# Third row buffer for the expert outputs, with reordered load and store issue and extra warm-up matmuls at the start of the expert phase

A Trainium2 kernel in raw Bass, reviewed for correctness before it was run.

## The reference

~~~python
import math
import jax, jax.numpy as jnp
from jax import lax
import numpy as np
D_MODEL = 1024
BATCH = 1
SEQ = 128
DEPTH = 1
DEC_BATCH = 1
DEC_SEQ = 512
PAST_LEN = 128
GRID_W = 64
N_HEADS = 8
QK_DIM = 64
V_DIM = 2 * QK_DIM
QK_COLS = N_HEADS * 2 * QK_DIM
V_COLS = N_HEADS * V_DIM
AXIS_DIM = QK_DIM // 2
ROPE_BASE = 10000.0
CONV_W = D_MODEL
CONV_K = 3
N_GROUPS = 4
EXPERTS_PER_GROUP = 4
N_EXPERTS = N_GROUPS * EXPERTS_PER_GROUP
TOP_K = 2
D_EXPERT = 512
Q_BLOCK = 128
IN_COLS = 3 * CONV_W + 2 * QK_COLS + V_COLS + 2 * D_MODEL
EPS = 1e-6
kernel_name = "hybrid_diffusion_conv_diffattn_hmoe_step"
def rms_norm(x, g):
    xf = x.astype(jnp.float32)
    xf = xf * lax.rsqrt(jnp.mean(xf * xf, axis=-1, keepdims=True) + EPS)
    return xf.astype(x.dtype) * g
def short_conv3(u, w):
    up = jnp.pad(u, ((0, 0), (1, 1), (0, 0)))
    return w[0] * up[:, :-2] + w[1] * up[:, 1:-1] + w[2] * up[:, 2:]
def axial_rope(x):
    n_tok = x.shape[1]
    rows = n_tok // GRID_W
    pos_row = jnp.repeat(jnp.arange(rows, dtype=jnp.float32), GRID_W)
    pos_col = jnp.tile(jnp.arange(GRID_W, dtype=jnp.float32), rows)
    inv_freq = 1.0 / (ROPE_BASE ** (jnp.arange(0, AXIS_DIM, 2, dtype=jnp.float32) / AXIS_DIM))
    half = AXIS_DIM // 2
    def rot(xa, pos):
        ang = pos[:, None] * inv_freq[None, :]
        cos = jnp.cos(ang)[None, :, None, None, :].astype(xa.dtype)
        sin = jnp.sin(ang)[None, :, None, None, :].astype(xa.dtype)
        x1, x2 = xa[..., :half], xa[..., half:]
        return jnp.concatenate([x1 * cos - x2 * sin, x1 * sin + x2 * cos], axis=-1)
    return jnp.concatenate([rot(x[..., :AXIS_DIM], pos_row), rot(x[..., AXIS_DIM:], pos_col)], axis=-1)
def diff_attention(q, k, v, lam):
    b, lq = q.shape[0], q.shape[1]
    nblk = lq // Q_BLOCK
    scale = 1.0 / math.sqrt(QK_DIM)
    qb = q.reshape(b, nblk, Q_BLOCK, N_HEADS, 2, QK_DIM).transpose(1, 0, 2, 3, 4, 5)
    def one_block(qblk):
        s = jnp.einsum('bqhcd,bkhcd->bchqk', qblk, k).astype(jnp.float32) * scale
        p = jax.nn.softmax(s, axis=-1)
        a = p[:, 0] - lam * p[:, 1]
        return jnp.einsum('bhqk,bkhv->bqhv', a.astype(v.dtype), v)
    o = lax.map(one_block, qb)
    return o.transpose(1, 0, 2, 3, 4).reshape(b, lq, N_HEADS, V_DIM)
def hier_moe(h, w_grp, b_grp, w_exp, b_exp, w1, w3, w2):
    shp = h.shape
    t = h.reshape(-1, shp[-1])
    g_logit = (t @ w_grp + b_grp).astype(jnp.float32)
    g_prob = jax.nn.softmax(g_logit, axis=-1)
    _, g_idx = lax.top_k(g_logit, 1)
    g_p = jnp.take_along_axis(g_prob, g_idx, axis=-1)
    e_logit = (t @ w_exp + b_exp).astype(jnp.float32).reshape(-1, N_GROUPS, EXPERTS_PER_GROUP)
    e_sel = jnp.take_along_axis(e_logit, g_idx[:, :, None], axis=1)[:, 0]
    top_v, top_i = lax.top_k(e_sel, TOP_K)
    w_top = jax.nn.softmax(top_v, axis=-1) * g_p
    expert_id = g_idx * EXPERTS_PER_GROUP + top_i
    combine = jnp.sum(jax.nn.one_hot(expert_id, N_EXPERTS, dtype=jnp.float32) * w_top[..., None], axis=1)
    combine = combine.astype(t.dtype)
    y = jnp.zeros_like(t)
    for e in range(N_EXPERTS):
        he = jax.nn.silu(t @ w1[e]) * (t @ w3[e])
        y = y + combine[:, e:e + 1] * (he @ w2[e])
    return y.reshape(shp)
def layer_forward(x, mod, is_latent, ctx_k, ctx_v, lam, lam_init,
                  norm1_g, w_in, conv_w, w_conv_out, q_norm_g, k_norm_g, subln_g,
                  w_attn_out, w_o, norm2_g, w_grp, b_grp, w_exp, b_exp, w1, w3, w2):
    b, l = x.shape[0], x.shape[1]
    shift1, scale1, gate1, shift2, scale2, gate2 = jnp.split(mod, 6, axis=-1)
    h = rms_norm(x, norm1_g) * (1 + scale1) + shift1
    z = h @ w_in
    sizes = [CONV_W, CONV_W, CONV_W, QK_COLS, QK_COLS, V_COLS, D_MODEL]
    idx = list(np.cumsum(sizes))
    cb, cc, cx, q, k, v, gc, ga = jnp.split(z, idx, axis=-1)
    y_conv = (cb * short_conv3(cc * cx, conv_w)) @ w_conv_out
    q = rms_norm(q.reshape(b, l, N_HEADS, 2, QK_DIM), q_norm_g)
    k = rms_norm(k.reshape(b, l, N_HEADS, 2, QK_DIM), k_norm_g)
    v = v.reshape(b, l, N_HEADS, V_DIM)
    if is_latent:
        q = axial_rope(q)
        k_lat = axial_rope(k)
        k_all = jnp.concatenate([k_lat, ctx_k], axis=1)
        v_all = jnp.concatenate([v, ctx_v], axis=1)
    else:
        k_all, v_all = k, v
    o = diff_attention(q, k_all, v_all, lam)
    o = rms_norm(o, subln_g) * (1.0 - lam_init)
    y_attn = o.reshape(b, l, V_COLS) @ w_attn_out
    mixed = jax.nn.sigmoid(gc) * y_conv + jax.nn.sigmoid(ga) * y_attn
    x = x + gate1 * (mixed @ w_o)
    h2 = rms_norm(x, norm2_g) * (1 + scale2) + shift2
    x = x + gate2 * hier_moe(h2, w_grp, b_grp, w_exp, b_exp, w1, w3, w2)
    return x, k, v
def setup_inputs(seed: int = 0) -> dict:
    key = jax.random.key(seed)
    ks = jax.random.split(key, 32)
    f32 = jnp.float32
    def nrm(k, shape, scale=1.0):
        return jax.random.normal(k, shape, f32) * scale
    d = D_MODEL
    return {
        "x_prompt": nrm(ks[0], (BATCH, SEQ, d)),
        "x_sample": nrm(ks[1], (DEC_BATCH, DEC_SEQ, d)),
        "cache_k": nrm(ks[2], (DEC_BATCH, DEPTH, PAST_LEN, N_HEADS, 2, QK_DIM)),
        "cache_v": nrm(ks[3], (DEC_BATCH, DEPTH, PAST_LEN, N_HEADS, V_DIM)),
        "c": nrm(ks[4], (DEC_BATCH, d)),
        "c_ctx": nrm(ks[5], (d,)),
        "w_ada": nrm(ks[6], (DEPTH, d, 6 * d), d ** -0.5),
        "b_ada": nrm(ks[7], (DEPTH, 6 * d), 0.02),
        "norm1_g": 1.0 + nrm(ks[8], (DEPTH, d), 0.02),
        "w_in": nrm(ks[9], (DEPTH, d, IN_COLS), d ** -0.5),
        "conv_w": nrm(ks[10], (DEPTH, CONV_K, CONV_W), CONV_K ** -0.5),
        "w_conv_out": nrm(ks[11], (DEPTH, CONV_W, d), CONV_W ** -0.5),
        "q_norm_g": 1.0 + nrm(ks[12], (DEPTH, QK_DIM), 0.02),
        "k_norm_g": 1.0 + nrm(ks[13], (DEPTH, QK_DIM), 0.02),
        "lambda_q1": nrm(ks[14], (DEPTH, QK_DIM), 0.1),
        "lambda_k1": nrm(ks[15], (DEPTH, QK_DIM), 0.1),
        "lambda_q2": nrm(ks[16], (DEPTH, QK_DIM), 0.1),
        "lambda_k2": nrm(ks[17], (DEPTH, QK_DIM), 0.1),
        "subln_g": 1.0 + nrm(ks[18], (DEPTH, V_DIM), 0.02),
        "w_attn_out": nrm(ks[19], (DEPTH, V_COLS, d), V_COLS ** -0.5),
        "w_o": nrm(ks[20], (DEPTH, d, d), d ** -0.5),
        "norm2_g": 1.0 + nrm(ks[21], (DEPTH, d), 0.02),
        "w_grp": nrm(ks[22], (DEPTH, d, N_GROUPS), d ** -0.5),
        "b_grp": nrm(ks[23], (DEPTH, N_GROUPS), 0.01),
        "w_exp": nrm(ks[24], (DEPTH, d, N_EXPERTS), d ** -0.5),
        "b_exp": nrm(ks[25], (DEPTH, N_EXPERTS), 0.01),
        "w1": nrm(ks[26], (DEPTH, N_EXPERTS, d, D_EXPERT), d ** -0.5),
        "w3": nrm(ks[27], (DEPTH, N_EXPERTS, d, D_EXPERT), d ** -0.5),
        "w2": nrm(ks[28], (DEPTH, N_EXPERTS, D_EXPERT, d), D_EXPERT ** -0.5),
    }
def reference(x_prompt, x_sample, cache_k, cache_v, c, c_ctx,
              w_ada, b_ada, norm1_g, w_in, conv_w, w_conv_out, q_norm_g, k_norm_g,
              lambda_q1, lambda_k1, lambda_q2, lambda_k2, subln_g, w_attn_out, w_o,
              norm2_g, w_grp, b_grp, w_exp, b_exp, w1, w3, w2):
    xp = x_prompt
    xs = x_sample
    new_k_list = []
    new_v_list = []
    for l in range(DEPTH):
        lam_init = 0.8 - 0.6 * math.exp(-0.3 * l)
        lam = (jnp.exp(jnp.sum((lambda_q1[l] * lambda_k1[l]).astype(jnp.float32)))
               - jnp.exp(jnp.sum((lambda_q2[l] * lambda_k2[l]).astype(jnp.float32)))
               + lam_init)
        mod_ctx = (jax.nn.silu(c_ctx) @ w_ada[l] + b_ada[l])[None, None, :]
        mod_lat = (jax.nn.silu(c) @ w_ada[l] + b_ada[l])[:, None, :]
        shared = (norm1_g[l], w_in[l], conv_w[l], w_conv_out[l], q_norm_g[l], k_norm_g[l],
                  subln_g[l], w_attn_out[l], w_o[l], norm2_g[l], w_grp[l], b_grp[l],
                  w_exp[l], b_exp[l], w1[l], w3[l], w2[l])
        xp, k_ctx, v_ctx = layer_forward(xp, mod_ctx, False, None, None, lam, lam_init, *shared)
        new_k_list.append(k_ctx)
        new_v_list.append(v_ctx)
        xs, _, _ = layer_forward(xs, mod_lat, True, cache_k[:, l], cache_v[:, l], lam, lam_init, *shared)
    new_k = jnp.stack(new_k_list, axis=1)
    new_v = jnp.stack(new_v_list, axis=1)
    return (xp, xs, new_k, new_v)
_drawn_inputs = setup_inputs
def setup_inputs(seed=0):
    import zlib
    import numpy as np
    out = dict(_drawn_inputs(seed))
    spreads = {}
    factors = {'q_norm_g': 6.288,
     'k_norm_g': 2.826,
     'lambda_q1': 8.0,
     'lambda_q2': 4.457,
     'lambda_k2': 3.253,
     'subln_g': 13.319,
     'b_grp': 15.51,
     'b_exp': 14.283,
     'cache_k': 8.0,
     'cache_v': 8.0,
     'norm2_g': 3.943}
    for name, (base, spread) in spreads.items():
        noise = np.random.default_rng([zlib.crc32(name.encode()), seed]).standard_normal(out[name].shape)
        drawn = base * np.exp(spread * noise) if base else spread * noise
        out[name] = __import__('jax').numpy.asarray(drawn.astype(out[name].dtype))
    for name, factor in factors.items():
        out[name] = (out[name] * factor).astype(out[name].dtype)
    return out
~~~

## The kernel before

This version passed the check below.

Parts that the change does not touch are left out, as marked.

~~~python
import math
from contextlib import ExitStack
import numpy as np
import concourse.bass as bass
from concourse import mybir
P = 128
D = 1024
N_LAT = 512
N_CTX = 128
T = N_LAT + N_CTX
NT = T // P
CTX = NT - 1
KT = D // P
HEADS = 8
QK = 64
GROUP_HEADS = 4
GROUPS = HEADS // GROUP_HEADS
GW = GROUP_HEADS * P
KEYS = T
KCOLS = KEYS + N_CTX
EXPERTS = 16
EGROUPS = 4
PER_GROUP = EXPERTS // EGROUPS
FF = 512
SLOTS = 128
SLOT_BITS = 7
CHUNKS = T // SLOTS
CH = 4096
PAIR_ROWS = 1024
PAIRS_ALL = 2 * PAIR_ROWS
W_SLOTS = 4
ACT_TILES = 3
LANE = 64
ADA_LANE = 32
ADA_LANES = 4
ADA_STEPS = KT * 2 // ADA_LANES
LAST_PAIR = 5
ADA_PAIRS = [(0, 2), (1, 3), (4, 5), (6, 7), (8, 9), (10, 11)]
EPS = 1e-6
LAM_INIT = 0.8 - 0.6 * math.exp(0.0)
SM_SCALE = 1.0 / math.sqrt(QK)
BIG = 1e30
COL = {}
for _name, _n in (("b_ada", 48), ("g1", 8), ("g2", 8), ("conv", 24), ("subln", 1), ("cT", 16), ("tokid", NT)):
    COL[_name] = (sum(n for _, n in COL.values()), _n)
COLS = sum(n for _, n in COL.values())
ROW = {}
for _name, _n in (("qg", 64), ("kg", 64), ("lam", 256), ("b_route", 20), ("desc", 4), ("ebase", 16)):
    ROW[_name] = (sum(n for _, n in ROW.values()), _n)
ROWS = sum(n for _, n in ROW.values())
TIME = (0, 3, 1, 4, 2)
PAIR_TILES = ((3, 1), (4, 2))
PAIR_OFFSET = (64, 192)
V_AT = (0, 1, 2, 3, 5)
Q, K, V_ROUND = range(3)
# ... lines 56 to 59 left out
START_BANK = {("xT", 1): 0, ("xT", 0): 2, ("xT", 3): 4, ("ada", 0): 6, ("adaT", 0): 7, ("xT", 2): 0, ("xT", 5): 2, ("xT", 4): 4, ("ada", 1): 6,
              ("adaT", 1): 6, ("xT", 7): 2, ("xT", 6): 4, ("qk", 0): 0, ("prod", (0, 0, "p1")): 1, ("prod", (0, 1, "p1")): 7,
              **{("prod", (0, 0, name)): bank for name, bank in (("p6", 2), ("p7", 3), ("p5", 4), ("p2", 5), ("p3", 6), ("p4", 0))}}
START_EMPTIED = [("ada", 0), ("adaT", 0), ("xT", 1), ("xT", 0), ("xT", 3), ("xT", 2), ("ada", 1), ("adaT", 1), ("xT", 5), ("xT", 4), ("xT", 7), ("xT", 6),
                 ("prod", (0, 0, "p1")), ("prod", (0, 1, "p1")), ("qk", 0)]
LATER_PARTS = ("p6", "p7", "p5", "p2", "p3", "p4")
FEATURES = [("cc", 0), ("cx", 0), ("cb", 0), ("cc", 1), ("cx", 1), ("cb", 1), ("gc", 0), ("gc", 1), ("cv", 0), ("cv", 1), ("ga", 0), ("ga", 1),
            ("at", 0), ("at", 1)]
FCHUNK = {name: j for j, name in enumerate(FEATURES)}
FJOBS = 2 * len(FEATURES)
PRODUCTS = ("p1", "p6", "p7", "p5", "p2", "p3", "p4")
BANKS = 6
HALF = T // 2
QUARTER = T // 4
ROUND_LOADS = 16 * 3 * GROUPS // 2
O_SLOT, LATE_SLOT = (2, 0), (1, 3)
EARLIER = (32, 32, 0, 0, 0, 0, 32, 32, 0)
DEEP = "p4"
PARTS = (("p1", "p6"), ("p7", "p5"), ("p2", "p3", "p4"))
FILLS = []
# ... lines 80 to 85 left out
FILL = {fill: n for n, fill in enumerate(FILLS)}
FC, FEV = {}, {}
# ... lines 88 to 101 left out
CTX_AT = 0
ITEMS = GROUP_HEADS * (NT - 1) + 1
# ... lines 104 to 108 left out
WIDE = 2
# ... lines 110 to 162 left out
JOBS = psum_jobs()
INDEX = {(kind, n): j for j, (kind, n, _) in enumerate(JOBS)}
EMPTIED = [None] * len(JOBS)
# ... lines 166 to 180 left out
FREED_BY = [sorted({max(i for i in range(j) if bank in banks_of(i)) for bank in banks_of(j) if any(bank in banks_of(i) for i in range(j))})
            for j in range(len(JOBS))]
RULES = 5
PAIRS = 4
EMPTY = 1024
COUPLES = EXPERTS // 2
QUADS = COUPLES // 2
WHOLE = COUPLES - 2
TILES = COUPLES + QUADS
TABLE = TILES + EXPERTS * CHUNKS
TOKEN_TILES = [col for t in range(COUPLES) for col in ((t,) if t % 2 else (t, COUPLES + t // 2))]
XG = 3
# ... lines 193 to 209 left out
HOMES = 9
LOADS = [name for t in range(COUPLES) for name in matrices(t)]
HELD_BY = dict(zip(LOADS[HOMES:], freed_in_order()))
HOME = {}
# ... lines 214 to 224 left out
EARLY_ROWS, LATE_ROWS = 64, 32
ADDS = sum(2 if t < WHOLE else 1 for t in range(COUPLES)) + sum(len(half_lanes(j)) for j in range(QUADS))
def build(nc, io):
    f32, i32, u32 = mybir.dt.float32, mybir.dt.int32, mybir.dt.uint32
    ALU, ACT, AX = mybir.AluOpType, mybir.ActivationFunctionType, mybir.AxisListType.X
    mult, add, sub = ALU.mult, ALU.add, ALU.subtract
    with ExitStack() as ctx:
        def sb(name, cols, dt=f32, rows=P):
            return ctx.enter_context(nc.sbuf_tensor(name, [rows, cols], dt))
        def sem(name):
            return ctx.enter_context(nc.semaphore(name))
# ... lines 236 to 277 left out
        psum = ctx.enter_context(nc.psum_tensor("psum", [P, 4096], f32))
        def psum_at(off):
            return psum[:, off:off + 512]
        Z = 10240
# ... lines 282 to 325 left out
        masks = at(Z + 15412, 2 * NT * EXPERTS).rearrange("p (i j e) -> p i j e", i=NT, j=2)
        rank = at(Z + 15572, 2 * NT)
        counts, over, scan, scan2 = at(Z + 15680, 16), at(Z + 15696, 16), at(Z + 15712, 32), at(Z + 15744, 32)
        key, sorted_at, room = at(Z + 16768, 16), at(Z + 16784, 16), at(Z + 16800, 16)
# ... lines 330 to 339 left out
        hot_homes = [hots[:, 512:768], ropeS[:, 0:256], ropeS[:, 256:512], ropeC[:, 256:512], at(Z + 3584, 2 * SLOTS)]
        slot_hot = [home.rearrange("p (j s) -> p j s", j=2) for home in hot_homes]
        wide_hot = [at(off, 4 * TABLE).rearrange("p (j e) -> p j e", j=2)
                    for off in (Z + 15776, Z + 15776 + 4 * TABLE, Z, Z + 4 * TABLE, Z + 3072)]
        first_looked = at(Z + 1152, 2 * CTX * EXPERTS).rearrange("p (n e) -> p n e", e=EXPERTS)
        first_at, first_past = at(Z + 1280, 2 * CTX), at(Z + 1288, 2 * CTX)
        first_hot = at(Z + 2048, 2 * CTX * SLOTS).rearrange("p (n s) -> p n s", s=SLOTS)
        pair_hot = at(Z + 16512, NT * 2 * TILES).rearrange("p (i j e) -> p i j e", i=NT, j=2)
        xg = [at(1024 * b, 1024) for b in range(XG)]
        xgT_half = at(3072, 1024).rearrange("p (k s) -> p k s", k=KT)
        xgT = at(4096, 1024).rearrange("p (k s) -> p k s", k=KT)
        sg, hh = at(Z + 4096, 512), at(Z + 4608, 512)
        sg_half, hh_half = ropeS[:, 0:512], hots[:, 0:512]
        hhT = at(Z + 16384, 512).rearrange("p (k s) -> p k s", k=4)
        hhT_half = at(Z + 16896, 512).rearrange("p (k s) -> p k s", k=4)
        gated = [at(Z + 9216, 1024), at(9216, 1024)]
        gate2 = at(Z + 14336, 2048).rearrange("p (v n) -> p v n", v=2)
        acc = x_sb[:, 4 * D:5 * D]
        slot = [ring[:, CH * s:CH * (s + 1)] for s in range(W_SLOTS)]
        raw_slot = [slot[j].rearrange("p (k n) -> p k n", k=KT) for j in range(2)]
        sum_slot = [slot[2 + j].rearrange("p (s k n) -> p s k n", s=4, k=4) for j in range(2)]
        o_slot = [slot[2].rearrange("p (k n) -> p k n", k=KT), slot[0].rearrange("p (k n) -> p k n", k=KT)]
        late_slot = [slot[1].rearrange("p (k n) -> p k n", k=KT), slot[3].rearrange("p (k n) -> p k n", k=KT)]
        homes = (slot[2], slot[0], at(5120, CH), x_sb[:, 0:CH], at(Z + 10240, CH), at(Z + 5120, CH), slot[1], slot[3], at(Z, CH))
        wide_home = [home.rearrange("p (k n) -> p k n", k=KT) for home in homes]
        down_home = [home.rearrange("p (k n) -> p k n", k=4) for home in homes]
        pair = [psum[:, 1024 * j:1024 * (j + 1)] for j in range(PAIRS)]
        table_psum, first_psum = psum[:, 3584:3584 + TILES], psum[:, 3616:3617]
        wide_psum = psum[:, 2560:2560 + 2 * TABLE]
        count_psum = [psum[:, 2816 + 16 * n:2832 + 16 * n] for n in range(2)]
        shifted_psum = psum[:, 3840:3904]
# ... lines 371 to 373 left out
        def row(name):
            return rows[:, ROW[name][0]:ROW[name][0] + ROW[name][1]]
        rows_dram, h2_dram = io["rows_scratch"], io["h2_scratch"]
        def chunk_src(name):
            kind, n = name
            w = {"ada": io["w_ada"], "in": io["w_in"], "conv": io["w_conv_out"], "attn": io["w_attn_out"], "o": io["w_o"]}[kind]
            return w[:, 512 * n:512 * (n + 1)].rearrange("(k p) n -> p k n", p=P)
        def up_src(w, e):
# ... lines 382 to 442 left out
        block = ctx.enter_context(nc.Block())
        def emptied(eng, j):
            who, count = EMPTIED[j]
            eng.wait_ge(s_emptied[who], count)
        def job_done(eng, kind, n):
            eng.wait_ge(s_job, INDEX[(kind, n)] + 1)
        def job_psum(kind, n):
            bank = 512 * job_bank(INDEX[(kind, n)])
# ... lines 451 to 466 left out
        def kept_count(z):
            return 4 * (z // NT) + z % NT
        def kept(tile):
            return v_sb[:, V_AT[tile], :]
        def more_chunks(eng, body):
# ... lines 472 to 481 left out
        def _(sp):
            sp.dma_start(cols[:, :], io["cols"]).then_inc(s_cols, 16)
            sp.dma_start(x_sb[:, 0:4 * D].rearrange("p (i n) -> p i n", i=4), io["x_sample"].rearrange("(i p) n -> p i n", p=P)).then_inc(s_x, 16)
            sp.dma_start(x_sb[:, 4 * D:], io["x_prompt"]).then_inc(s_x, 16)
            first_q = chunk_src(("in", 6))
            def load_early(p):
# ... lines 488 to 496 left out
            sp.dma_start(raw_slot[0][:, 4:KT, :], first_q[:, 4:KT, :]).then_inc(s_raw[0], 16)
            sp.dma_start(rows[:, :], io["rows"].to_broadcast([P, ROWS])).then_inc(s_rows, 16)
            table = io["rope"].rearrange("p (s i d) -> p s i d", s=2, i=4)
            placed = ropet.rearrange("p (s i d) -> p s i d", s=2, i=4)
# ... lines 501 to 512 left out
            load_round(0, K)
            sp.dma_start(rwts[:, :], io["w_route"]).then_inc(s_rwts, 16)
            job_done(sp, "xT", 6)
            load_pair(2)
# ... lines 517 to 523 left out
            load_round(1, Q)
            sp.wait_ge(s_vprod, len(PRODUCTS))
            load_round(1, K)
            job_done(sp, "prod", (3, 1, "p4"))
# ... lines 528 to 530 left out
            def load_feature(j):
# ... lines 532 to 536 left out
                elif j == 1:
                    sp.wait_ge(s_vprod, len(PRODUCTS) * GROUPS)
                else:
                    sp.wait_ge(s_fp, chunk_done(j - 2))
# ... lines 541 to 548 left out
            for s in range(2):
                for v in range(2):
                    mod_row(mod2[:, s, v, :], 2 * (s + 1) + v).then_inc(s_m2rows, 16)
            sp.dma_start(x_sb[:, 0:4 * D].rearrange("p (i n) -> p i n", i=4), io["x_sample"].rearrange("(i p) n -> p i n", p=P)).then_inc(s_xback, 16)
            sp.dma_start(x_sb[:, 4 * D:], io["x_prompt"]).then_inc(s_xback, 16)
            sp.wait_ge(s_fp, chunk_done(FCHUNK[("at", 0)]))
            for n in range(2):
# ... lines 556 to 572 left out
            def load(part, which, t, e):
                name = (part, which, t)
                if name in HELD_BY:
                    last_use(HELD_BY[name])
                u = HOME[name]
                if part == "down":
                    sp.dma_start(down_home[u], down_src(e)).then_inc(s_expert[u], 16)
                else:
                    sp.dma_start(wide_home[u], up_src(io["w1"] if part == "gate" else io["w3"], e)).then_inc(s_expert[u], 16)
            for i in range(NT - 1):
                sp.wait_ge(s_x2, 2 * i + 2)
                sp.dma_start(io["y_sample"][P * i:P * (i + 1), :], x_sb[:, D * i:D * (i + 1)]).then_inc(s_outx, 16)
                sp.wait_ge(s_h2, i + 1)
                sp.dma_start(h2_dram[P * i:P * (i + 1), :], h2[:, i, :]).then_inc(s_h2out, 16)
            sp.wait_ge(s_order, 1)
            a, b = expert_at(COUPLES - 1), expert_at(COUPLES)
            load("gate", "a", 0, a)
            job_done(sp, "wo", 2 * NT - 1)
            load("gate", "b", 0, b)
            sp.wait_ge(s_xg[0], 16)
            load("up", "a", 0, a)
            sp.wait_ge(s_outx, 16 * CTX)
            load("up", "b", 0, b)
            sp.wait_ge(s_x2, 2 * NT)
            sp.wait_ge(s_last_scaled, 1)
            load("down", "a", 0, a)
            sp.wait_ge(s_h2out, 16 * CTX)
            load("down", "b", 0, b)
            a, b = expert_at(COUPLES - 2), expert_at(COUPLES + 1)
            sp.wait_ge(s_late, 1)
            load("gate", "a", 1, a)
            load("gate", "b", 1, b)
            sp.wait_ge(s_wtable, NT)
            load("up", "a", 1, a)
            load("up", "b", 1, b)
# ... lines 608 to 613 left out
            def more(r, c, k):
                sp.wait_ge(s_d, k * 2 + 2 * TILES)
                e = sp.value_load(meta[0:1, bass.ds(r + 48, 1)], min_val=0, max_val=EXPERTS - 1)
                for j, w in enumerate((io["w1"], io["w3"])):
                    sp.dma_start(wide_home[j], up_src(w, e)).then_inc(s_ofw, 16)
                sp.dma_start(down_home[2], down_src(e)).then_inc(s_ofw, 16)
            more_chunks(sp, more)
            job = sp.value_load(meta[0:1, 32:33], min_val=0, max_val=EXPERTS * CHUNKS)
            sp.wait_ge(s_outx, 16 * CTX)
            sp.wait_ge(s_last_outx, 16)
            sp.wait_ge(s_nk, 16 * GROUPS)
            sp.wait_ge(s_nv, 16 * GROUPS)
# ... lines 626 to 631 left out
        def _(pool):
            steps = [0]
            def link(ins):
                steps[0] += 1
                ins.then_inc(s_pool, 1)
                pool.wait_ge(s_pool, steps[0])
            nc.gpsimd.memset(ones[:, :], 1.0).then_inc(s_const, 1)
            link(nc.gpsimd.memset(ident[:, :], 0.0))
            nc.gpsimd.affine_select(out=ident[:, :], in_=ident[:, :], compare_op=ALU.not_equal, fill=1.0, base=0,
                                    pattern=[[-1, P]], channel_multiplier=1).then_inc(s_const, 1)
            link(nc.gpsimd.memset(tri[:, :], 0.0))
            nc.gpsimd.affine_select(out=tri[:, :], in_=tri[:, :], compare_op=ALU.is_ge, fill=1.0, base=0,
                                    pattern=[[-1, P]], channel_multiplier=1).then_inc(s_const, 1)
            nc.gpsimd.iota(ramp[:, :], pattern=[[1, P]], base=0, channel_multiplier=0).then_inc(s_ramp, 1)
            def weight_sum(w, made, step, signal, value):
                w11, w12, w21, w22 = w[:, 0:4, 0:256], w[:, 4:8, 0:256], w[:, 0:4, 256:512], w[:, 4:8, 256:512]
# ... lines 648 to 651 left out
                nc.gpsimd.tensor_tensor(out[:, 0:2], a_[:, 0:2], b_[:, 0:2], op)
                nc.gpsimd.tensor_tensor(out[:, 2:4], a_[:, 2:4], b_[:, 2:4], op).then_inc(signal, 1)
            def deep_weight_sum(w, step, value):
                w11, w12, w21, w22 = (w[:, 4 + 2 * d:6 + 2 * d, 256 + P * i:256 + P * (i + 1)] for i in range(2) for d in range(2))
# ... lines 656 to 658 left out
                if step != 1:
                    pool.wait_ge(s_fs, value + step)
                nc.gpsimd.tensor_tensor(out, a_, b_, op).then_inc(s_fs, 1)
            def round_sum(m, step):
                if (m, step) == (0, 0):
# ... lines 664 to 667 left out
            def rope(z):
# ... lines 669 to 672 left out
                if zz == 0:
                    if g:
                        emptied(pool, INDEX[("kcT", g - 1)])
                        pool.wait_ge(s_pv, ITEMS * g)
                    pool.dma_start(kc, io["cache_k"][:, GW * g:GW * (g + 1)]).then_inc(s_kc, 16)
                    pool.dma_start(v_sb[:, 4, :], io["cache_v"][:, GW * g:GW * (g + 1)]).then_inc(s_vc, 16)
                pool.wait_ge(s_zn, z + 1)
                if z >= 2:
# ... lines 681 to 683 left out
                if i == CTX:
# ... lines 685 to 687 left out
                    if which == 1:
                        pool.wait_ge(s_zr, z + 1)
                        pool.dma_start(io["new_k"][:, GW * g:GW * (g + 1)], qk_r[b]).then_inc(s_nk, 16)
                    return
                src = qk_n[b].rearrange("p (s x a f) -> p s x a f", s=8, x=2, a=2)
# ... lines 693 to 696 left out
                pool.wait_ge(s_m1, z + 1 - z // NT - (part == NT - 1))
                nc.gpsimd.tensor_tensor(qk_r[b], qk_r[b], qk_s[b], add).then_inc(s_zr, 1)
            for step in range(4):
                round_sum(0, step)
            job_done(pool, "ada", 1)
            for g in range(GROUPS):
                for r in (Q, K):
                    m = 3 * g + r + 1
                    for part in range(NT):
                        rope(round_start(g, r) + part)
                        if part < 4:
                            if part == 0 and m == 2:
                                job_done(pool, "prod", (0, 1, "p4"))
                            if part == 0 and m == 4:
                                pool.wait_ge(s_vprod, len(PRODUCTS))
                            if part == 0 and m == 5:
                                job_done(pool, "prod", (3, 1, "p4"))
# ... lines 714 to 718 left out
            for j in range(len(FEATURES)):
                if j == 0:
                    job_done(pool, "prod", (4, 1, "p4"))
                elif j == 1:
                    pool.wait_ge(s_vprod, len(PRODUCTS) * GROUPS)
                    pool.wait_ge(s_fp, fill_done(0, "p1"))
                else:
# ... lines 726 to 731 left out
            def gather(b, index, signal, rows_=T):
                nc.gpsimd.indirect_dma_start(xg[b], None, h2_dram[0:rows_, :], bass.IndirectOffsetOnAxis(ap=index, axis=0),
                                             bounds_check=rows_ - 1, oob_is_err=False).then_inc(signal, 16)
            def take_rows(lat, ctx_, signal, value):
                nc.gpsimd.indirect_dma_start(acc, None, io["y_sample"], bass.IndirectOffsetOnAxis(ap=lat, axis=0),
                                             bounds_check=N_LAT - 1, oob_is_err=False).then_inc(signal, 16)
                pool.wait_ge(signal, value)
                nc.gpsimd.tensor_tensor(unused[:, 2:3], ones[:, 0:1], ones[:, 0:1], mult)
                nc.gpsimd.indirect_dma_start(acc, None, io["y_prompt"], bass.IndirectOffsetOnAxis(ap=ctx_, axis=0),
                                             bounds_check=N_CTX - 1, oob_is_err=False).then_inc(signal, 16)
            def put_rows(lat, ctx_, signal):
                nc.gpsimd.indirect_dma_start(io["y_sample"], bass.IndirectOffsetOnAxis(ap=lat, axis=0), acc, None,
                                             bounds_check=N_LAT - 1, oob_is_err=False).then_inc(signal, 16)
                nc.gpsimd.indirect_dma_start(io["y_prompt"], bass.IndirectOffsetOnAxis(ap=ctx_, axis=0), acc, None,
                                             bounds_check=N_CTX - 1, oob_is_err=False).then_inc(signal, 16)
            pool.wait_ge(s_m2rows, 64)
            pool.wait_ge(s_x2, 2 * CTX + 1)
            nc.gpsimd.tensor_tensor(gate1[:, 0, 0:512], x_sb[:, D * CTX:D * CTX + 512], mod2[:, 0, 1, 0:512], mult).then_inc(s_last_wide, 1)
            pool.wait_ge(s_slot, 1)
            pool.wait_ge(s_h2out, 16 * CTX)
            gather(0, idxc[:, 0:1], s_xg[0], N_LAT)
            pool.wait_ge(s_slot, 2)
            pool.wait_ge(s_last_h2out, 16)
            added = [0]
            def add_rows(n, lo, hi, lat, ctx_):
                pool.wait_ge(s_prod, 2 * n + 2)
                if added[0]:
                    pool.wait_ge(s_put_lat, 16 * added[0])
                nc.gpsimd.indirect_dma_start(io["y_sample"], bass.IndirectOffsetOnAxis(ap=lat, axis=0), gated[n % 2][lo:hi, :], None,
                                             bounds_check=N_LAT - 1, oob_is_err=False, compute_op=add).then_inc(s_put_lat, 16)
                if added[0]:
                    pool.wait_ge(s_put_ctx, 16 * added[0])
                nc.gpsimd.indirect_dma_start(io["y_prompt"], bass.IndirectOffsetOnAxis(ap=ctx_, axis=0), gated[n % 2][lo:hi, :], None,
                                             bounds_check=N_CTX - 1, oob_is_err=False, compute_op=add).then_inc(s_put_ctx, 16)
                added[0] += 1
            def gather_next(n):
                if n < TILES:
                    pool.wait_ge(s_T, n - XG + 1)
                    gather(n % XG, idx_row[:, TOKEN_TILES[n]:TOKEN_TILES[n] + 1], s_xg[n % XG])
            for n in range(1, XG):
                gather(n, idx_row[:, TOKEN_TILES[n]:TOKEN_TILES[n] + 1], s_xg[n])
            gather_next(XG)
            pool.wait_ge(s_late_out, 16)
            pool.wait_ge(s_meta, 1)
            for v in range(2):
                pool.dma_start(gate2[:, v, :], rows_dram[48 + 8 * v:56 + 8 * v, :].rearrange("a b -> (a b)").unsqueeze(0)
                               .to_broadcast([P, D])).then_inc(s_g2rows, 16)
            gather_next(XG + 1)
            pool.wait_ge(s_outx, 16 * CTX)
            pool.wait_ge(s_last_outx, 16)
            pool.wait_ge(s_shifted, 1)
            def add_main(t):
# ... lines 784 to 809 left out
            def more(r, c, k):
# ... lines 811 to 817 left out
                nc.gpsimd.tensor_copy(idxc[:, 3:4], idx_ctx[:, now])
                nc.gpsimd.tensor_copy(ctx_now[:, 0:1], is_ctx[:, now]).then_inc(s_pool, 1)
                pool.wait_ge(s_pool, k + (copies + 1))
                nc.gpsimd.tensor_tensor(unused[:, 0:1], ones[:, 0:1], ones[:, 0:1], mult)
# ... lines 822 to 830 left out
        def _(act):
            A = nc.scalar.activation
# ... lines 833 to 852 left out
            for i in range(ACT_TILES):
                A(xn[:, i, :], x_sb[:, D * i:D * (i + 1)], ACT.Square, accum_out=stat[:, i:i + 1]).then_inc(s_xss, 1)
            act.wait_ge(s_xss, NT)
            act.wait_ge(s_const, 4)
            A(stat[:, NT:2 * NT], stat[:, 0:NT], ACT.Sqrt, bias=eps[:, :], scale=1.0 / D).then_inc(s_xsd, 1)
            act.wait_ge(s_xrs, 1)
            for i in range(ACT_TILES):
                A(xn[:, i, :], x_sb[:, D * i:D * (i + 1)], ACT.Copy, scale=stat[:, 2 * NT + i:2 * NT + i + 1]).then_inc(s_xn, 1)
            ada_copy(0)
            xT_copy(1)
# ... lines 863 to 898 left out
            for g in range(GROUPS):
# ... lines 900 to 948 left out
                def exps(n, fifth):
# ... lines 950 to 952 left out
                    S = psum[:, 1536 * (n % 2):1536 * (n % 2 + 1)]
# ... lines 954 to 971 left out
                emptied(act, INDEX[("prod", (3 * g + 2, 0, "p4"))])
                act.wait_ge(s_vprod, len(PRODUCTS) * g + 1)
                A(first_p, v_psum("p1"), ACT.Copy).then_inc(s_vp1, 1)
                exps(start + 1, False)
                exps(start + 2, False)
                act.wait_ge(s_vread, 6 * g + 5)
                act.dma_start(io["new_v"][:, GW * g:GW * (g + 1)], v_sb[:, 5, :]).then_inc(s_nv, 16)
                for m in range(2, ITEMS + 2):
                    n = start + m
# ... lines 981 to 1025 left out
            for j in range(2 * NT):
                i, half = divmod(j, 2)
                act.wait_ge(s_x2, j + 1)
                A(h2[:, i, 512 * half:512 * (half + 1)], x_sb[:, D * i + 512 * half:D * i + 512 * (half + 1)], ACT.Square,
                  accum_out=stat[:, j:j + 1]).then_inc(s_x2ss, 1)
                evict("x2T", j, x2T[:, i, 4 * half:4 * half + 4, :], job_psum("x2T", j)[:, 0:512].rearrange("p (k t) -> p k t", k=4))
                if half:
                    act.wait_ge(s_x2sum, i + 1)
                    A(stat[:, 3 * NT + i:3 * NT + i + 1], stat[:, 2 * NT + i:2 * NT + i + 1], ACT.Sqrt, bias=eps[:, :],
                      scale=1.0 / D).then_inc(s_x2sd, 1)
            act.wait_ge(s_last_rstd, 1)
            act.wait_ge(s_last_wide, 2)
            A(h2[:, CTX, :], gate1[:, 0, :], ACT.Copy, scale=stat[:, 5 * NT - 1:5 * NT]).then_inc(s_last_scaled, 1)
            act.wait_ge(s_rexp_in, 1)
            A(g_exp, g_less, ACT.Exp)
            A(e_exp, e_less, ACT.Exp).then_inc(s_rexp, 1)
            act.wait_ge(s_h2, NT)
            act.dma_start(h2_dram[P * CTX:P * NT, :], h2[:, CTX, :]).then_inc(s_last_h2out, 16)
            act.dma_start(io["y_prompt"], x_sb[:, D * CTX:D * NT]).then_inc(s_last_outx, 16)
            def tokens_T(n, half=False):
                act.wait_ge(s_T, n + 1)
                A((xgT_half if half else xgT).rearrange("p k s -> p (k s)"), psum[:, 0:1024], ACT.Copy).then_inc(s_xgT, 1)
            def silu_main(n):
                act.wait_ge(s_gate_mm, n + 1)
                if n:
                    act.wait_ge(s_hh, n)
                A(sg, gate_psum, ACT.Silu).then_inc(s_sg, 1)
            def silu_half(t):
                act.wait_ge(s_half_mm, t + 1)
                if t:
                    act.wait_ge(s_hh_half, t)
                up, gate = half_base(t), LANE - half_base(t)
                A(sg_half[up:up + LANE, :], half_psum[gate:gate + LANE, :], ACT.Silu).then_inc(s_sg_half, 1)
# ... lines 1059 to 1107 left out
        def _(dve):
            V = nc.vector
# ... lines 1110 to 1124 left out
            for i in range(ACT_TILES, NT):
                V.tensor_scalar(xn[:, i, :], x_sb[:, D * i:D * (i + 1)], stat[:, 2 * NT + i:2 * NT + i + 1], None, mult).then_inc(s_xn, 1)
            dve.wait_ge(s_const, 4)
            halves = ident[:, :].rearrange("p (c h l) -> p c h l", c=2, h=2)
# ... lines 1129 to 1182 left out
            C = ropet[:, 0:256].rearrange("p (i d) -> p i d", i=4)
            S = ropet[:, 256:512].rearrange("p (i x a f) -> p i x a f", i=4, x=2, a=2)
# ... lines 1185 to 1246 left out
            def value_read(g, name, out, value, last=True):
                dve.wait_ge(s_vprod, len(PRODUCTS) * g + PRODUCTS.index(name) + 1)
                ins = V.tensor_tensor(out, v_psum(name), value, add)
                if last:
# ... lines 1251 to 1384 left out
            def feature_job(q, between):
# ... lines 1386 to 1395 left out
                def join_deep():
# ... lines 1397 to 1409 left out
                    has_read(DEEP, 2)
                def block(n, lo, hi, kept):
                    return kept if plain is None else plain[:, n, lo:hi]
                def times(n, a, lo, hi, value):
                    out = t_m[:, a, lo:hi] if kind == "cx" else factor[:, n, lo:hi]
                    return V.tensor_tensor(out, value, factor[:, n, lo:hi], mult)
# ... lines 1416 to 1680 left out
            dve.wait_ge(s_x2, 2 * NT)
            V.tensor_tensor(gate1[:, 0, 512:D], x_sb[:, D * CTX + 512:D * NT], mod2[:, 0, 1, 512:D], mult).then_inc(s_last_wide, 1)
            rank_distance()
            x2_sum(NT - 1)
# ... lines 1685 to 1751 left out
            def gate_difference():
                dve.wait_ge(s_g2rows, 32)
                link(V.tensor_tensor(gate2[:, 1, :], gate2[:, 1, :], gate2[:, 0, :], sub))
            dve.wait_ge(s_wslot, 1)
            def hidden(t):
# ... lines 1757 to 1760 left out
                V.scalar_tensor_tensor(out=hh, in0=up_psum, scalar=w_slot[:, t:t + 1], in1=sg, op0=mult, op1=mult).then_inc(s_hh, 1)
            def hidden_half(t):
                dve.wait_ge(s_sg_half, t + 1)
                if t >= 2:
                    dve.wait_ge(s_HT_half, t - 1)
                lanes = slice(half_base(t), half_base(t) + LANE)
                tile = COUPLES + t // 2
                V.scalar_tensor_tensor(out=hh_half[lanes, :], in0=half_psum[lanes, :], scalar=w_slot[lanes, tile:tile + 1],
                                       in1=sg_half[lanes, :], op0=mult, op1=mult).then_inc(s_hh_half, 1)
            adds_before = {}
            for t in range(COUPLES):
                adds_before[out_main(t)] = 2 if t < WHOLE else 1
            for j in range(QUADS):
                adds_before[out_half(j)] = len(half_lanes(j))
            def slot_gates(n, tile):
                if n >= 2:
                    added = 16 * sum(adds_before[m] for m in range(n - 1))
                    dve.wait_ge(s_put_lat, added)
                    dve.wait_ge(s_put_ctx, added)
                V.scalar_tensor_tensor(out=gated[n % 2], in0=gate2[:, 1, :], scalar=is_ctx[:, tile:tile + 1], in1=gate2[:, 0, :],
                                       op0=mult, op1=add).then_inc(s_gate, 1)
            def rows_made(n):
                dve.wait_ge(s_gate, n + 1)
                for half in range(2):
                    dve.wait_ge(s_d, 2 * n + half + 1)
                    part = gated[n % 2][:, 512 * half:512 * (half + 1)]
                    V.tensor_tensor(part, psum[:, 3072 + 512 * half:3584 + 512 * half], part, mult).then_inc(s_prod, 1)
            hidden(0)
            hidden_half(0)
            gate_difference()
            slot_gates(0, 0)
            rows_made(0)
            for t in range(1, COUPLES - 1):
                hidden(t)
                hidden_half(t)
                n = out_main(t)
                slot_gates(n, t)
                rows_made(n)
                if t % 2:
                    slot_gates(n + 1, COUPLES + t // 2)
                    rows_made(n + 1)
# ... lines 1802 to 1830 left out
        def _(pe):
# ... lines 1832 to 1837 left out
            pe.wait_ge(s_siluc, 1)
            def keep_busy(n, bank):
                for _ in range(n):
                    mm(psum_at(512 * bank).rearrange("p (a b) -> p a b", a=4), ident[:, :], ident[:, :].unsqueeze(1).to_broadcast([P, 4, P]),
# ... lines 1842 to 2204 left out
            def route(i):
                ps = open_job("route", i)
                route_part(i, ps, 0)
                route_part(i, ps, 1).then_inc(s_job, 1)
            def rank(i):
                ps = open_job("rank", i)
                pe.wait_ge(s_mask, i + 1)
# ... lines 2212 to 2224 left out
            for j in range(2 * NT):
# ... lines 2226 to 2233 left out
                if j == 2 * NT - 1:
                    wo_part(j, ps, 1, range(1))
                    rank(NT - 2)
                    count(NT - 1)
                    wo_part(j, ps, 1, range(1, 4)).then_inc(s_job, 1)
# ... lines 2239 to 2247 left out
            ps = open_job("route", NT - 1)
            route_part(NT - 1, ps, 0)
            pe.wait_ge(s_w[LATE_SLOT[0]], 32)
            pe.wait_ge(s_w[LATE_SLOT[1]], 32)
            ada_part(LAST_PAIR, late_psum, range(0, 1), late_slot)
            x2_T(2 * NT - 1)
            keep_busy(1, 1)
            route_part(NT - 1, ps, 1).then_inc(s_job, 1)
            ada_part(LAST_PAIR, late_psum, range(1, 2), late_slot)
            first_table(0)
            ada_part(LAST_PAIR, late_psum, range(2, 3), late_slot)
            first_table(1).then_inc(s_table, 1)
            ada_part(LAST_PAIR, late_psum, range(3, ADA_STEPS), late_slot).then_inc(s_late, 1)
            rank(NT - 1)
            count(NT)
            keep_busy(5, 1)
            emptied(pe, INDEX[("route", NT - 1)])
            def tokens_T(b, gathered, value):
                pe.wait_ge(gathered, value)
                for t in range(KT):
                    every = xg[b].rearrange("p (q k) -> p k q", k=KT)
                    last = tr(psum[:, P * t:P * (t + 1)], every[:, t, :], ident[:, :])
                last.then_inc(s_T, 1)
            def next_tokens(n):
                if n:
                    pe.wait_ge(s_xgT, n)
                tokens_T(n % XG, s_xg[n % XG], 16 * (n // XG + 1))
            def weight_table(tiles):
                for i in tiles:
                    pe.wait_ge(s_whot, i + 1)
                    for j in range(2):
# ... lines 2279 to 2359 left out
            def half_down(j):
# ... lines 2361 to 2363 left out
                if j == 0:
                    lo, hi, w = lanes.pop()
                    lanes += [(lo, lo + 32, w), (lo + 32, hi, w)]
                for half in range(2):
                    out, cols_ = down_bank(n, half), slice(512 * half, 512 * (half + 1))
                    for k in range(4):
                        for lo, hi, w in lanes:
                            last = mm(out[lo:hi, :], hhT_half[:, k, lo:hi], w[:, k, cols_], start=(k == 0), stop=(k == 3))
                    last.then_inc(s_d, 1)
            next_tokens(0)
            pe.wait_ge(s_xgT, TOKEN_TILES.index(0) + 1)
            main_part(0, "gate", gate_psum, range(0, KT - NT))
            for i in range(NT):
                last = main_part(0, "gate", gate_psum, range(KT - NT + i, KT - NT + i + 1))
                if i == NT - 1:
                    last.then_inc(s_gate_mm, 1)
                table(i)
            pe.wait_ge(s_late_rows, 1)
            pick_lanes(late_T_psum, late_rows).then_inc(s_lateT, 1)
            main_up(0)
            pe.wait_ge(s_order, 1)
            weight_table(range(NT))
            pe.wait_ge(s_rows_f, 1)
            mm(shifted_psum[0:32, 0:1], ident[:, 32:LANE], rows_out[:, COUPLES:COUPLES + 1], start=True, stop=True)
            mm(shifted_psum[0:32, 1:WHOLE], ident[:, 96:P], rows_out[:, 1:WHOLE], start=True, stop=True)
            mm(shifted_psum[0:LANE, 32:32 + QUADS], ident[:, LANE:P], rows_out[:, COUPLES:TILES], start=True, stop=True)
            mm(shifted_psum[0:LANE, 32 + QUADS:33 + QUADS], ident[:, LANE:P], rows_out[:, 0:1], start=True, stop=True).then_inc(s_shift, 1)
            next_tokens(1)
            emptied(pe, INDEX[("rank", NT - 1)])
            half_gate_up(0)
            pe.wait_ge(s_late_mod, 1)
            tr(late_rows_psum[0:16, 0:P], rowpack[:, 48:64], ident[:, :]).then_inc(s_late_packT, 1)
            hidden_T(0)
            next_tokens(2)
            half_hidden_T(0)
            pe.wait_ge(s_late_copied, 1)
            pe.wait_ge(s_shifted, 1)
            main_down(0)
            for t in range(1, COUPLES - 2):
                main_gate(t)
                main_up(t)
                half_gate_up(t)
                hidden_T(t)
                next_tokens(2 + out_main(t))
# ... lines 2408 to 2464 left out
def kernel(**inputs):
# ... lines 2466 to 2486 left out
    io = {name: nc.dram_tensor("in_" + name, a.shape, f32, kind="ExternalInput").ap() for name, a in arrays.items()}
    outs = {"y_prompt": (N_CTX, D), "y_sample": (N_LAT, D), "new_k": (P, D), "new_v": (P, D)}
    for name, shape in outs.items():
        io[name] = nc.dram_tensor(name, shape, f32, kind="ExternalOutput").ap()
    for name, shape, dt in (("rows_scratch", (64, P), f32), ("h2_scratch", (T, D), f32), ("y_scratch", (PAIRS_ALL, D), f32),
                            ("table_scratch", (SLOTS, EXPERTS * CHUNKS), u32)):
        io[name] = nc.dram_tensor(name, shape, dt, kind="Internal").ap()
# ... lines 2494 to 2498 left out
~~~

## The change

The change deepens the pipeline that scales expert rows and adds them into the outputs: `gated` goes from two buffers to three, so VectorE can prepare a tile while two accumulating DMAs are still draining. The third buffer is the context tile of `x_sb`, which is free once it has been stored to `y_prompt`. The first token gather also gets the DMA engines with less competition, because one weight load and the last `h2`/`y_prompt` stores now wait for it. A few more `keep_busy` matmuls cover TensorE's waiting time around the first token tiles.

~~~diff
--- before.py
+++ after.py
@@ -351,9 +351,9 @@
         sg, hh = at(Z + 4096, 512), at(Z + 4608, 512)
         sg_half, hh_half = ropeS[:, 0:512], hots[:, 0:512]
         hhT = at(Z + 16384, 512).rearrange("p (k s) -> p k s", k=4)
         hhT_half = at(Z + 16896, 512).rearrange("p (k s) -> p k s", k=4)
-        gated = [at(Z + 9216, 1024), at(9216, 1024)]
+        gated = [at(Z + 9216, 1024), at(9216, 1024), x_sb[:, 4 * D:5 * D]]
         gate2 = at(Z + 14336, 2048).rearrange("p (v n) -> p v n", v=2)
         acc = x_sb[:, 4 * D:5 * D]
         slot = [ring[:, CH * s:CH * (s + 1)] for s in range(W_SLOTS)]
         raw_slot = [slot[j].rearrange("p (k n) -> p k n", k=KT) for j in range(2)]
@@ -587,10 +587,10 @@
             sp.wait_ge(s_order, 1)
             a, b = expert_at(COUPLES - 1), expert_at(COUPLES)
             load("gate", "a", 0, a)
             job_done(sp, "wo", 2 * NT - 1)
+            sp.wait_ge(s_xg[0], 16)
             load("gate", "b", 0, b)
-            sp.wait_ge(s_xg[0], 16)
             load("up", "a", 0, a)
             sp.wait_ge(s_outx, 16 * CTX)
             load("up", "b", 0, b)
             sp.wait_ge(s_x2, 2 * NT)
@@ -756,13 +756,13 @@
             def add_rows(n, lo, hi, lat, ctx_):
                 pool.wait_ge(s_prod, 2 * n + 2)
                 if added[0]:
                     pool.wait_ge(s_put_lat, 16 * added[0])
-                nc.gpsimd.indirect_dma_start(io["y_sample"], bass.IndirectOffsetOnAxis(ap=lat, axis=0), gated[n % 2][lo:hi, :], None,
+                nc.gpsimd.indirect_dma_start(io["y_sample"], bass.IndirectOffsetOnAxis(ap=lat, axis=0), gated[n % len(gated)][lo:hi, :], None,
                                              bounds_check=N_LAT - 1, oob_is_err=False, compute_op=add).then_inc(s_put_lat, 16)
                 if added[0]:
                     pool.wait_ge(s_put_ctx, 16 * added[0])
-                nc.gpsimd.indirect_dma_start(io["y_prompt"], bass.IndirectOffsetOnAxis(ap=ctx_, axis=0), gated[n % 2][lo:hi, :], None,
+                nc.gpsimd.indirect_dma_start(io["y_prompt"], bass.IndirectOffsetOnAxis(ap=ctx_, axis=0), gated[n % len(gated)][lo:hi, :], None,
                                              bounds_check=N_CTX - 1, oob_is_err=False, compute_op=add).then_inc(s_put_ctx, 16)
                 added[0] += 1
             def gather_next(n):
                 if n < TILES:
@@ -1039,8 +1039,9 @@
             act.wait_ge(s_rexp_in, 1)
             A(g_exp, g_less, ACT.Exp)
             A(e_exp, e_less, ACT.Exp).then_inc(s_rexp, 1)
             act.wait_ge(s_h2, NT)
+            act.wait_ge(s_xg[0], 16)
             act.dma_start(h2_dram[P * CTX:P * NT, :], h2[:, CTX, :]).then_inc(s_last_h2out, 16)
             act.dma_start(io["y_prompt"], x_sb[:, D * CTX:D * NT]).then_inc(s_last_outx, 16)
             def tokens_T(n, half=False):
                 act.wait_ge(s_T, n + 1)
@@ -1772,19 +1773,21 @@
                 adds_before[out_main(t)] = 2 if t < WHOLE else 1
             for j in range(QUADS):
                 adds_before[out_half(j)] = len(half_lanes(j))
             def slot_gates(n, tile):
-                if n >= 2:
-                    added = 16 * sum(adds_before[m] for m in range(n - 1))
+                if n == 2:
+                    dve.wait_ge(s_last_outx, 16)
+                if n >= len(gated):
+                    added = 16 * sum(adds_before[m] for m in range(n - len(gated) + 1))
                     dve.wait_ge(s_put_lat, added)
                     dve.wait_ge(s_put_ctx, added)
-                V.scalar_tensor_tensor(out=gated[n % 2], in0=gate2[:, 1, :], scalar=is_ctx[:, tile:tile + 1], in1=gate2[:, 0, :],
+                V.scalar_tensor_tensor(out=gated[n % len(gated)], in0=gate2[:, 1, :], scalar=is_ctx[:, tile:tile + 1], in1=gate2[:, 0, :],
                                        op0=mult, op1=add).then_inc(s_gate, 1)
             def rows_made(n):
                 dve.wait_ge(s_gate, n + 1)
                 for half in range(2):
                     dve.wait_ge(s_d, 2 * n + half + 1)
-                    part = gated[n % 2][:, 512 * half:512 * (half + 1)]
+                    part = gated[n % len(gated)][:, 512 * half:512 * (half + 1)]
                     V.tensor_tensor(part, psum[:, 3072 + 512 * half:3584 + 512 * half], part, mult).then_inc(s_prod, 1)
             hidden(0)
             hidden_half(0)
             gate_difference()
@@ -2259,9 +2262,9 @@
             first_table(1).then_inc(s_table, 1)
             ada_part(LAST_PAIR, late_psum, range(3, ADA_STEPS), late_slot).then_inc(s_late, 1)
             rank(NT - 1)
             count(NT)
-            keep_busy(5, 1)
+            keep_busy(7, 1)
             emptied(pe, INDEX[("route", NT - 1)])
             def tokens_T(b, gathered, value):
                 pe.wait_ge(gathered, value)
                 for t in range(KT):
@@ -2387,10 +2390,12 @@
             mm(shifted_psum[0:32, 0:1], ident[:, 32:LANE], rows_out[:, COUPLES:COUPLES + 1], start=True, stop=True)
             mm(shifted_psum[0:32, 1:WHOLE], ident[:, 96:P], rows_out[:, 1:WHOLE], start=True, stop=True)
             mm(shifted_psum[0:LANE, 32:32 + QUADS], ident[:, LANE:P], rows_out[:, COUPLES:TILES], start=True, stop=True)
             mm(shifted_psum[0:LANE, 32 + QUADS:33 + QUADS], ident[:, LANE:P], rows_out[:, 0:1], start=True, stop=True).then_inc(s_shift, 1)
+            emptied(pe, INDEX[("rank", NT - 1)])
+            keep_busy(1, 4)
             next_tokens(1)
-            emptied(pe, INDEX[("rank", NT - 1)])
+            keep_busy(1, 4)
             half_gate_up(0)
             pe.wait_ge(s_late_mod, 1)
             tr(late_rows_psum[0:16, 0:P], rowpack[:, 48:64], ident[:, :]).then_inc(s_late_packT, 1)
             hidden_T(0)
~~~

## The check

The check is the build for the chip, then a run in the instruction-level simulator with its race detector on. The run must end, and the outputs must be finite and agree with the reference within bounds. The ways it can end:

A. it passes
B. a data race: two accesses to the same memory (SBUF, PSUM or DRAM) that nothing orders, a PSUM bank conflict among them
C. a semaphore race: a wait that different increments can meet, or an increment or clear that is not ordered with a wait and can change what the wait sees
D. deadlock or hang: instructions wait on each other for ever, whether the build finds the cycle, the simulator stops, or the run times out
E. NaN or inf turns up in an output or on the way
F. wrong values: finite, but they differ from the reference by more than the check allows
G. a read of memory that was never written or still holds another tile's data, or an access out of bounds
H. the build refuses the kernel: no space, an operand or instruction that the hardware rules do not allow, or a check of the builder such as low-precision accumulation
I. the chip stops the program with an error

## The review, before the run

**Third `gated` buffer, `x_sb[:, 4 * D:5 * D]`.** Its earlier readers are these:
- PE reads it in the last x2 transposes. Act's `evict("x2T", ...)` for that job comes before Act's store.
- Act's `Square` reads it and increments `s_x2ss`; DVE's `x2_sum` waits for that, and Act waits for `s_x2sum` before its store.
- Pool and DVE read it in the two `gate1` products. Both increment `s_last_wide`, and Act waits for 2.
- The `y_prompt` store itself reads it.

All of these precede `.then_inc(s_last_outx, 16)`. The first writer is `slot_gates(2, ...)`, which now has `if n == 2: dve.wait_ge(s_last_outx, 16)`. The visible call order is 0, 1, 2 (t=1 is odd, so half tile 0 gets n=2), so that wait precedes every write of this buffer. The weight home in `x_sb` is `x_sb[:, 0:CH]`, columns 0 to 4095, so there is no overlap.

**Reuse distance.** Tile n takes over the buffer of n-3. The wait sums `adds_before[m]` over `range(n - 3 + 1)`, that is m = 0..n-3, which is exactly the earlier owner and everything before it. For n=3 it covers tile 0 (two adds, value 32). Pool waits for `16 * added[0]` on each semaphore before the next add, so partial increments of a later DMA cannot satisfy an earlier threshold. Both DMA sources and both DVE uses index with `len(gated)`, so producer and consumer agree.

**Alias with `acc`.** `take_rows` refills `acc` only in the overflow chunks. Those read output rows that must already hold all the adds, so the add DMAs should be finished by then. The line with that wait is not shown. It would have been needed before the change for the DRAM rows.

**`gated[0]` against the delayed `h2` store.** If `h2`'s context tile shares `at(Z + 9216, 1024)`, delaying its store could expose the first DVE write. It does not: `gate_difference` waits for `s_g2rows` 32, and Pool issues those loads only after waiting for `s_last_h2out`.

**Act's new wait on `s_xg[0]`, as a deadlock.** Gather 0 needs `s_slot` 1 and `s_h2out` 16*CTX. The second comes from SP's stores of the four latent tiles, which precede SP's own `s_xg[0]` wait. The first rests on `first_table` in PE and on DVE. Act has already issued the last x2T eviction and both router exponentials. Pool waits for `s_last_h2out` only after issuing gather 0. Gather 0 is bounded to `N_LAT` rows, so it does not need the context tile. No cycle appears.

**The same wait, as a semaphore race.** The next increment on `s_xg[0]` is `gather_next(XG)`. Pool reaches it only after `s_last_h2out`, which follows Act's wait. It also waits for `s_T` 1, which follows completion of gather 0.

**SP order.** Gate b of couple 0 now loads after gather 0. Gather 0 needs neither that weight nor anything behind it, and per-home `s_expert` counts are unchanged.

**PSUM.** `keep_busy(7, 1)` stays at the same program point as `keep_busy(5, 1)`, and bank 1 is next written by PE in `tokens_T`. `keep_busy(1, 4)` is the least trusted place, since the definition of `half_psum` is not shown. The visible map is:
- banks 0-1: tokens
- bank 5: `wide_psum` and counts
- banks 6-7: down outputs
- bank 7: tables and shifted rows

Gate and up are written before `emptied(pe, INDEX[("rank", NT - 1)])`, while `half_gate_up(0)` was placed directly after it. Bank 4 is therefore the rank bank and the half-tile bank. Both new matmuls follow that wait, moved up with them, and precede the half tile's own starting matmuls. Late-modulation data cannot be there, because `half_gate_up(0)` already wrote the bank before `s_late_mod`. The moved wait adds no cycle, since `s_rows_f` already needs all the ranks.

**Shapes and numerics.** The new buffer is 1024 fp32 columns like the others, with the same operations in the same order of adds. The warm-up results are overwritten by fresh accumulation groups.

Chances: A 89%, B 5%, C 1%, D 2%, E 0.5%, F 1.5%, G 0.5%, H 0.3%, I 0.2%.

Forecast: A.

## The result

The version passed the check. It also gave the right result on a Trainium2 chip.

## Which parts matter

Each of these was run through the same check:

- the change without its part at lines 591 to 760 (from `load("gate", "b", 0, b)`) of the kernel before: failed with a data race ("RaceCondition: Single-core race (core 0) / READ(arena) without proper synchronization with prior op WRITE(arena) which is DVE instruction #1097, but this READ is only synchronized with DVE instructions through #1093. The current op is SDMA packets on SWDGE queue 0 (qPoolDynamic) engines 0,1,2,3,4,5,6,7,8,9,10,11,12,13,14,15 (#24 on engine 0). / Prior Instruction I-4875 : DVE TensorTensor wait:S[down_done]>=7 out=[dt.float32@arena_set+19456:[[27648, 128], [1, 512]]] in=[dt.float32@psum_set+3072:[[4096, 128], [1, 512]], dt.float32@arena_set+19456:[[27648, ")
- the change without its part at lines 764 to 764 (from `nc.gpsimd.indirect_dma_start(io["y_prompt"], bass.IndirectOffsetOnAxis`) of the kernel before: failed with a data race ("RaceCondition: Single-core race (core 0) / READ(arena) without proper synchronization with prior op WRITE(arena) which is DVE instruction #1097, but this READ is only synchronized with DVE instructions through #1093. The current op is SDMA packets on SWDGE queue 0 (qPoolDynamic) engines 0,1,2,3,4,5,6,7,8,9,10,11,12,13,14,15 (#25 on engine 0). / Prior Instruction I-4875 : DVE TensorTensor wait:S[down_done]>=7 out=[dt.float32@arena_set+19456:[[27648, 128], [1, 512]]] in=[dt.float32@psum_set+3072:[[4096, 128], [1, 512]], dt.float32@arena_set+19456:[[27648, ")
- the change without its part at lines 1043 to 1780 (from `act.dma_start(h2_dram[P * CTX:P * NT, :], h2[:, CTX, :]).then_inc(s_la`) of the kernel before: failed with a data race ("RaceCondition: Single-core race (core 0) / WRITE(arena) without proper synchronization with prior op READ(arena) that updates latent_rows_added to 128, but this WRITE only waited on latent_rows_added >= 112. The prior op is SDMA packets on SWDGE queue 0 (qPoolDynamic) engines 0,1,2,3,4,5,6,7,8,9,10,11,12,13,14,15 (#31 on engine 0). / Prior Instruction I-1165 :  PL DMACopy out=[dt.float32@y_sample_set:[[1024, 512], [1, 1024]]] in=[dt.float32@arena_set+19456:[[27648, 96], [1, 1024]], dt.uint32@slot_rows_set+2:[[92, 96], [1, 1]], R[Pool_val_511_1163]] queue")

## Why

**What orders three buffers.** Tile n uses `gated[n % len(gated)]` in four places: the base written by `slot_gates`, the product in `rows_made`, and the sources of the `y_sample` and `y_prompt` adds. A new owner of a buffer must wait until the add DMAs of tile n-3 have finished reading it. The line is `added = 16 * sum(adds_before[m] for m in range(n - len(gated) + 1))`, waited for on both `s_put_lat` and `s_put_ctx`. For n=3 it covers tile 0, two adds, value 32. Pool holds each add until the earlier ones on the same semaphore have completed (`pool.wait_ge(s_put_lat, 16 * added[0])`), so a threshold cannot be met by a later DMA's partial increments. That serialisation also keeps two adds into one output tensor from being in flight together.

**Consumer index, two runs.** With the `y_sample` source left at `gated[n % 2]`, and likewise with only the `y_prompt` source left so, the detector reports a read racing a DVE write.
- The write waits for `S[down_done]>=7`. By `2 * n + half + 1` that is n=3, half 0.
- Its output, arena 19456, is Z + 9216, the offset given to `gated[0]`.
- The reader fits tile 2. Under modulo 2 it reads buffer 0, and its wait `2 * n + 2` = 6 covers DVE only through the second product of tile 2.
- Four DVE instructions then lead from #1093 to #1097: `hidden(2)`, `hidden_half(2)`, `slot_gates(3)` and the first product of tile 3, if `hidden` issues one instruction.

The read would also have taken the wrong tile's rows. The first run also undid the SP reorder, but the racing reader is on `qPoolDynamic`, so that reorder did not cause this failure.

**Producer and wait, third run.** Here `slot_gates` kept modulo 2 and its old wait, while `rows_made` and Pool used three buffers. Act's new wait on `s_xg[0]` was left out too, but the reported pair is a Pool add DMA and a write of the buffer it reads. The detector reports a write that waited for 112 against a DMA that brings the count to 128.
- The DMA reads arena 19456, and its row list starts at column 2 of `slot_rows`. That fits main tile 2, which is output n=3, in buffer 0.
- The old sum for n=4 covers tiles 0 to 2. It equals 7 adds if half tile 0 makes three, and `half_lanes` is left out above.
- `slot_gates(4)` under modulo 2 then overwrites buffer 0 with nothing that makes it wait for the first add of tile 3 to finish reading it.

The whole change sends n=4 to buffer 1, whose last owner was tile 1.

**First use of `x_sb[:, 4 * D:5 * D]`.** The `y_prompt` store reads it, and `dve.wait_ge(s_last_outx, 16)` at n=2 orders that read before the first write. Under the old code n=2 waited for tile 0's adds, which Pool issues only after its own `pool.wait_ge(s_last_outx, 16)`. The new distance drops that path, so the explicit wait replaces it. The third run removed this wait but restored the old one, so it says nothing about the wait alone. Leaving out only this wait: not run.

**New waits on `s_xg[0]`.** In code order, Pool issues gather 0 after `s_slot` 1 and `s_h2out` 64. SP's four `h2` stores precede SP's wait for the gather. Pool waits for `s_last_h2out` only after issuing gather 0, so Act, which waits for the gather before that store, does not hold it up. The next increment of `s_xg[0]` follows Pool's `s_last_h2out` wait, hence Act's wait too. The complete version passing confirms there is no cycle.

**Bank 4.** Both `keep_busy(1, 4)` calls come after the moved `emptied(pe, INDEX[("rank", NT - 1)])` and before `half_gate_up(0)`. The detector accepted this. What bank 4 holds at this point of the expert phase is not visible above, and leaving that wait after the first call was not run.

**Not settled.** No run isolates the SP reorder, Act's new wait or the extra warm-up matmuls.

## On a chip

The version also gave the right result on a Trainium2 chip, as reported above, but one such result does not cover every timing of the DMAs and engines. The Trainium skill's PSUM page says that two engines on one bank and quadrant at once raise an error or return wrong data, so the ordering around the bank 4 warm-up is one thing that repeated chip runs would test. Whether the reordered stores and warm-up matmuls save time is not shown.

## The review in hindsight

The forecast was right. The deciding step was the reuse distance: "exactly the earlier owner and everything before it", joined with "both DVE uses index with `len(gated)`, so producer and consumer agree". The three runs with parts left out each break the agreement of the indices, the third together with the freeing wait, and fail with races, which supports that step. The first and third runs left out other parts as well, and no run changed the distance alone. The review also pointed to the wait that orders the first write of the new buffer, `if n == 2: dve.wait_ge(s_last_outx, 16)`. It did not mention that the old code had that order through Pool's adds.

One argument is weaker than it reads. That late-modulation data "cannot be there" is concluded from `half_gate_up(0)` having written the bank before `s_late_mod`. That presupposes that bank 4 is the half-tile bank, which the review had only inferred from the visible map and from where the `emptied` wait stood. It did name this place as the least trusted and said that the definition was not shown.

## What to carry to other kernels

When a ring gets one more buffer, list every place that computes its index, writers and DMA readers alike, together with the wait that frees a slot; here a single consumer left at the old modulus was already a data race. Recompute the freeing threshold in real increments for the first few tiles and compare it with the tile that last owned that buffer. Where a later reuse wait replaces an earlier one, look for an order the old wait gave by accident, such as the end of the new buffer's former use. The Trainium skill's page "DMA: Bandwidth & Descriptors" says that only the full completion count shows a DMA has finished, so thresholds that count only some of the adds in flight on a semaphore need adds that are serialised or counted separately. Separate counting does not make it safe to overlap accumulating DMAs: the same page says that when two touch the same bytes an update can be lost, so the later one has to wait for the earlier one's semaphore.
